# MLP tail rework: residual add moved to GpSimd, earlier loads for the next token group and for residual rows, and later accumulation adds in the last hidden chunk

A Trainium2 kernel in raw Bass, reviewed for correctness before it was run.

## The reference

~~~python
import math
import jax, jax.numpy as jnp
from jax import lax
import numpy as np
D_MODEL = 1024
BATCH = 1
SEQ = 2048
DEPTH = 1
CHUNK = 64
N_META = 16
Q_BLOCK = 128
MIX_WIDTH = D_MODEL
EPS = 1e-6
NEG = -1e30
DA_HEADS = 4
DA_WIDTH = MIX_WIDTH // 2
DA_V_DIM = DA_WIDTH // DA_HEADS
DA_HEAD_DIM = DA_V_DIM // 2
DA_QK = DA_HEADS * 2 * DA_HEAD_DIM
MLA_HEADS = 4
MLA_WIDTH = MIX_WIDTH - DA_WIDTH
MLA_V = MLA_WIDTH // MLA_HEADS
MLA_NOPE = 128
MLA_ROPE = 64
MLA_Q_RANK = D_MODEL // 4
MLA_KV_RANK = D_MODEL // 8
ROPE_THETA = 10000.0
IN_SIZES = (DA_QK, DA_QK, DA_WIDTH, MLA_Q_RANK, MLA_KV_RANK, MLA_ROPE)
IN_WIDTH = sum(IN_SIZES)
IN_SPLITS = tuple(int(s) for s in np.cumsum(IN_SIZES)[:-1])
D_FF = 4 * D_MODEL
kernel_name = "hymba_diffattn_mla_sandwich_block"
def _rms(x, g):
    xf = x.astype(jnp.float32)
    y = xf * lax.rsqrt(jnp.mean(xf * xf, axis=-1, keepdims=True) + EPS)
    return (y * g.astype(jnp.float32)).astype(x.dtype)
def _chunk_ids(pos):
    return jnp.where(pos < N_META, 0, (pos - N_META) // CHUNK + 1)
def _chunk_mask(qpos, kpos):
    return _chunk_ids(kpos)[None, :] <= _chunk_ids(qpos)[:, None]
def _sweep_query_blocks(fn, qs, L):
    n_blk = -(-L // Q_BLOCK)
    Lp = n_blk * Q_BLOCK
    def prep(q):
        b, h, _, d = q.shape
        q = jnp.pad(q, ((0, 0), (0, 0), (0, Lp - L), (0, 0)))
        return jnp.moveaxis(q.reshape(b, h, n_blk, Q_BLOCK, d), 2, 0)
    qpos = jnp.arange(Lp, dtype=jnp.int32).reshape(n_blk, Q_BLOCK)
    out = lax.map(lambda a: fn(a[0], *a[1]), (qpos, tuple(prep(q) for q in qs)))
    nb, b, h, qb, dv = out.shape
    out = jnp.moveaxis(out, 0, 2).reshape(b, h, Lp, dv)
    return out[:, :, :L]
def _rope_tables(L):
    inv_freq = 1.0 / (ROPE_THETA ** (jnp.arange(0, MLA_ROPE, 2, dtype=jnp.float32) / MLA_ROPE))
    ang = jnp.arange(L, dtype=jnp.float32)[:, None] * inv_freq[None, :]
    return jnp.cos(ang), jnp.sin(ang)
def _rope(x, cos, sin):
    half = x.shape[-1] // 2
    x1, x2 = x[..., :half], x[..., half:]
    c = cos.astype(x.dtype)
    s = sin.astype(x.dtype)
    return jnp.concatenate([x1 * c - x2 * s, x2 * c + x1 * s], axis=-1)
def _diff_attention(q, k, v, lq1, lk1, lq2, lk2, g_sub, lambda_init):
    B, L, _ = q.shape
    q = q.reshape(B, L, DA_HEADS, 2, DA_HEAD_DIM).transpose(0, 2, 1, 3, 4)
    k = k.reshape(B, L, DA_HEADS, 2, DA_HEAD_DIM).transpose(0, 2, 1, 3, 4)
    q1, q2 = q[..., 0, :], q[..., 1, :]
    k1, k2 = k[..., 0, :], k[..., 1, :]
    v = v.reshape(B, L, DA_HEADS, DA_V_DIM).transpose(0, 2, 1, 3)
    f32 = jnp.float32
    lam = (jnp.exp(jnp.sum(lq1.astype(f32) * lk1.astype(f32)))
           - jnp.exp(jnp.sum(lq2.astype(f32) * lk2.astype(f32))) + lambda_init)
    slopes = 2.0 ** (-8.0 * jnp.arange(1, DA_HEADS + 1, dtype=f32) / DA_HEADS)
    scale = DA_HEAD_DIM ** -0.5
    kpos = jnp.arange(L, dtype=jnp.int32)
    def blk(qp, q1b, q2b):
        mask = _chunk_mask(qp, kpos)
        dist = jnp.abs(qp[:, None] - kpos[None, :]).astype(f32)
        bias = jnp.where(mask[None], -slopes[:, None, None] * dist[None], NEG)
        s1 = jnp.einsum('bhqd,bhkd->bhqk', q1b, k1).astype(f32) * scale + bias
        s2 = jnp.einsum('bhqd,bhkd->bhqk', q2b, k2).astype(f32) * scale + bias
        a = jax.nn.softmax(s1, axis=-1) - lam * jax.nn.softmax(s2, axis=-1)
        return jnp.einsum('bhqk,bhkv->bhqv', a.astype(v.dtype), v)
    o = _sweep_query_blocks(blk, (q1, q2), L)
    o = _rms(o, g_sub) * (1.0 - lambda_init)
    return o.transpose(0, 2, 1, 3).reshape(B, L, DA_WIDTH)
def _mla(cq, ckv, kr, g_q, w_q_up, g_kv, w_kv_up, cos, sin):
    B, L, _ = cq.shape
    q = (_rms(cq, g_q) @ w_q_up).reshape(B, L, MLA_HEADS, MLA_NOPE + MLA_ROPE)
    q_nope = q[..., :MLA_NOPE]
    q_rope = _rope(q[..., MLA_NOPE:], cos[:, None, :], sin[:, None, :])
    kv = (_rms(ckv, g_kv) @ w_kv_up).reshape(B, L, MLA_HEADS, MLA_NOPE + MLA_V)
    k_nope, v = kv[..., :MLA_NOPE], kv[..., MLA_NOPE:]
    k_rope = _rope(kr, cos, sin)
    q = jnp.concatenate([q_nope, q_rope], axis=-1).transpose(0, 2, 1, 3)
    k = jnp.concatenate(
        [k_nope, jnp.broadcast_to(k_rope[:, :, None, :], (B, L, MLA_HEADS, MLA_ROPE))],
        axis=-1).transpose(0, 2, 1, 3)
    v = v.transpose(0, 2, 1, 3)
    scale = (MLA_NOPE + MLA_ROPE) ** -0.5
    kpos = jnp.arange(L, dtype=jnp.int32)
    def blk(qp, qb):
        bias = jnp.where(_chunk_mask(qp, kpos), 0.0, NEG).astype(jnp.float32)
        s = jnp.einsum('bhqd,bhkd->bhqk', qb, k).astype(jnp.float32) * scale + bias
        p = jax.nn.softmax(s, axis=-1)
        return jnp.einsum('bhqk,bhkv->bhqv', p.astype(v.dtype), v)
    o = _sweep_query_blocks(blk, (q,), L)
    return o.transpose(0, 2, 1, 3).reshape(B, L, MLA_WIDTH)
def setup_inputs(seed: int = 0) -> dict:
    key = jax.random.key(seed)
    ks = jax.random.split(key, 24)
    f32 = jnp.float32
    def nrm(k, shape, scale):
        return jax.random.normal(k, shape, f32) * scale
    def gain(k, shape):
        return 1.0 + 0.02 * jax.random.normal(k, shape, f32)
    return {
        "x": nrm(ks[0], (BATCH, SEQ, D_MODEL), 1.0),
        "meta_tokens": nrm(ks[1], (N_META, D_MODEL), 1.0),
        "g_attn_pre": gain(ks[2], (DEPTH, D_MODEL)),
        "w_in": nrm(ks[3], (DEPTH, D_MODEL, IN_WIDTH), D_MODEL ** -0.5),
        "da_lambda_q1": nrm(ks[4], (DEPTH, DA_HEAD_DIM), 0.1),
        "da_lambda_k1": nrm(ks[5], (DEPTH, DA_HEAD_DIM), 0.1),
        "da_lambda_q2": nrm(ks[6], (DEPTH, DA_HEAD_DIM), 0.1),
        "da_lambda_k2": nrm(ks[7], (DEPTH, DA_HEAD_DIM), 0.1),
        "g_da_sub": gain(ks[8], (DEPTH, DA_V_DIM)),
        "g_mla_q": gain(ks[9], (DEPTH, MLA_Q_RANK)),
        "w_mla_q_up": nrm(ks[10], (DEPTH, MLA_Q_RANK, MLA_HEADS * (MLA_NOPE + MLA_ROPE)), MLA_Q_RANK ** -0.5),
        "g_mla_kv": gain(ks[11], (DEPTH, MLA_KV_RANK)),
        "w_mla_kv_up": nrm(ks[12], (DEPTH, MLA_KV_RANK, MLA_HEADS * (MLA_NOPE + MLA_V)), MLA_KV_RANK ** -0.5),
        "w_o": nrm(ks[13], (DEPTH, MIX_WIDTH, D_MODEL), MIX_WIDTH ** -0.5),
        "g_attn_post": gain(ks[14], (DEPTH, D_MODEL)),
        "g_mlp_pre": gain(ks[15], (DEPTH, D_MODEL)),
        "w_ff1": nrm(ks[16], (DEPTH, D_MODEL, D_FF), D_MODEL ** -0.5),
        "w_ff2": nrm(ks[17], (DEPTH, D_FF, D_MODEL), D_FF ** -0.5),
        "g_mlp_post": gain(ks[18], (DEPTH, D_MODEL)),
    }
def reference(x, meta_tokens, g_attn_pre, w_in, da_lambda_q1, da_lambda_k1, da_lambda_q2,
              da_lambda_k2, g_da_sub, g_mla_q, w_mla_q_up, g_mla_kv, w_mla_kv_up, w_o,
              g_attn_post, g_mlp_pre, w_ff1, w_ff2, g_mlp_post):
    B = x.shape[0]
    meta = jnp.broadcast_to(meta_tokens.astype(x.dtype)[None], (B, N_META, D_MODEL))
    h = jnp.concatenate([meta, x], axis=1)
    L = h.shape[1]
    cos, sin = _rope_tables(L)
    for l in range(DEPTH):
        lambda_init = 0.8 - 0.6 * math.exp(-0.3 * l)
        u = _rms(h, g_attn_pre[l])
        proj = u @ w_in[l]
        q_da, k_da, v_da, cq, ckv, kr = jnp.split(proj, IN_SPLITS, axis=-1)
        y_da = _diff_attention(q_da, k_da, v_da, da_lambda_q1[l], da_lambda_k1[l],
                               da_lambda_q2[l], da_lambda_k2[l], g_da_sub[l], lambda_init)
        y_mla = _mla(cq, ckv, kr, g_mla_q[l], w_mla_q_up[l], g_mla_kv[l], w_mla_kv_up[l], cos, sin)
        mix = jnp.concatenate([y_da, y_mla], axis=-1) @ w_o[l]
        h = h + _rms(mix, g_attn_post[l])
        u = _rms(h, g_mlp_pre[l])
        f = jnp.square(jax.nn.relu(u @ w_ff1[l])) @ w_ff2[l]
        h = h + _rms(f, g_mlp_post[l])
    return h[:, N_META:]
_drawn_inputs = setup_inputs
def setup_inputs(seed=0):
    import zlib
    import numpy as np
    out = dict(_drawn_inputs(seed))
    spreads = {}
    factors = {'g_da_sub': 26.389,
     'g_mla_q': 8.0,
     'g_mla_kv': 8.0,
     'g_attn_post': 10.396,
     'g_mlp_pre': 38.593,
     'g_mlp_post': 62.882,
     'da_lambda_k1': 4.626,
     'da_lambda_q2': 4.882}
    for name, (base, spread) in spreads.items():
        noise = np.random.default_rng([zlib.crc32(name.encode()), seed]).standard_normal(out[name].shape)
        drawn = base * np.exp(spread * noise) if base else spread * noise
        out[name] = __import__('jax').numpy.asarray(drawn.astype(out[name].dtype))
    for name, factor in factors.items():
        out[name] = (out[name] * factor).astype(out[name].dtype)
    return out
~~~

## The kernel before

This version passed the check below.

Parts that the change does not touch are left out, as marked.

~~~python
import math
from contextlib import ExitStack
import numpy as np
import concourse.bass as bass
from concourse import mybir
F32 = mybir.dt.float32
F32R = mybir.dt.float32r
ALU = mybir.AluOpType
ACT = mybir.ActivationFunctionType
AX = mybir.AxisListType
P = 128
D = 1024
SEQ = 2048
META = 16
L = SEQ + META
CHUNK = 64
NT = SEQ // P
KD = D // P
EPS = 1e-6
NEG = -1e30
LOWEST = -3.0e38
DA_H, DA_HD, DA_V = 4, 64, 128
MLA_H, NOPE, ROPE, MLA_V = 4, 128, 64, 128
QR, KVR = 256, 128
DFF = 4096
DA_W = DA_H * DA_V
C_Q, C_KV, C_R = 3 * DA_W, 3 * DA_W + QR, 3 * DA_W + QR + KVR
IN_W = C_R + ROPE
LAMBDA_INIT = 0.8 - 0.6 * math.exp(-0.0)
DA_SCALE = DA_HD ** -0.5
MLA_SCALE = (NOPE + ROPE) ** -0.5
TOK_CHUNKS = [(0, META)] + [(META + 512 * i, 512) for i in range(SEQ // 512)]
EVEN_CHUNKS = [(c, min(416, L - c)) for c in range(0, L, 416)]
TILES = [(0, META)] + [(META + P * i, P) for i in range(NT)]
ds = bass.ds
def f32(ap):
    return ap.bitcast(F32)
def hold(engine, sem, value):
    engine.wait_ge(sem, value)
    engine.nop(nofuse=True)
def flat(ap):
    return ap.rearrange("a p n -> p (a n)")
class Memory:
# ... lines 44 to 50 left out
    def sb(self, name, shape, dt=F32):
        return self.ctx.enter_context(self.nc.sbuf_tensor(name, shape, dt))
    def ps(self, name, cols=512):
        return self.ctx.enter_context(self.nc.psum_tensor(name, [P, cols], F32))
    def sem(self, name):
        self.sems.append(self.nc.alloc_semaphore(name))
# ... lines 57 to 59 left out
def norm_in(nc, io, u_hi, u_lo, ident, g_col, eps, w_first):
    with ExitStack() as ctx:
        mem = Memory(nc, ctx)
        NX = 4
# ... lines 64 to 180 left out
def qk_proj(nc, io, scr, u_hi, u_lo, g_col, w_raw, cv_w):
    NM, NQ = 2 * DA_W // P, len(EVEN_CHUNKS)
# ... lines 183 to 289 left out
CV_W = 512
CV_COLS = [[(0, C_Q, QR + KVR + ROPE), (QR + KVR + ROPE, C_R + ROPE // 2, ROPE // 2), (QR + KVR + ROPE + ROPE // 2, C_R, ROPE // 2)],
           [(0, 2 * DA_W, DA_W)]]
def cv_proj(nc, io, scr, u_hi, u_lo, ident, g_col, eps, cv_w):
    W = CV_W
    NP = 4
    with ExitStack() as ctx:
# ... lines 297 to 319 left out
        N = len(TILES)
        KP = KD // NP
        with nc.Block() as block:
# ... lines 323 to 395 left out
            def _(dve):
# ... lines 397 to 401 left out
                def normalise(n):
# ... lines 403 to 412 left out
                    if n >= 2:
                        dve.wait_ge(cT_ready, n - 1)
                    dve.tensor_tensor(cn[0:rows, u, kr:kr + ROPE], tmp[0:rows, u, 0], tmp[0:rows, u, 1], ALU.add)
                    dve.tensor_tensor(cn[0:rows, u, swapped:swapped + ROPE], tmp[0:rows, u, 0], tmp[0:rows, u, 1], ALU.add)
                    dve.wait_ge(rstd_ready, n + 1)
                    dve.tensor_scalar(cn[0:rows, u, 0:QR], ps[u][0:rows, 0:QR], rstd[0:rows, u, 0:1], None, ALU.mult)
# ... lines 419 to 466 left out
def mla_up(nc, io, scr):
    NQF, NR = MLA_H * NOPE, MLA_H * ROPE
    WQ = NQF + 2 * NR
    WKV = MLA_H * (NOPE + MLA_V)
    KQ = QR // P
    HALF = ROPE // 2
    PIECES = [(0, META + 512)] + [(META + 512 * q, 512) for q in range(1, SEQ // 512)]
    with ExitStack() as ctx:
# ... lines 475 to 484 left out
        NS = 8
        out = mem.sb("mu_out", [P, NS, 512])
        NB = 8
# ... lines 488 to 506 left out
        Q_AT = 8
# ... lines 508 to 520 left out
        def before(last):
            return max((i for i, b in enumerate(first_banks) for w in range(2 if jobs[i][1] == "rope" else 1)
                        if b + w <= last - NB), default=None)
        def take(engine, who, i):
            if i >= NS:
                engine.wait_ge(stored[i % NS], 16 * (i // NS))
            if who != "pool":
                engine.wait_ge(sums_ready, i + 1)
            rows, cols = size(jobs[i])
            return out[0:rows, i % NS, 0:cols], ps[first_banks[i] % NB][0:rows, 0:cols]
        with nc.Block() as block:
# ... lines 532 to 574 left out
            def _(pool):
# ... lines 576 to 580 left out
                for i in range(len(jobs)):
                    if takers[i] == "pool":
                        r = ropes[i]
                        dst, _ = take(pool, "pool", i)
                        pool.wait_ge(rot_ready, 2 * r + 2)
                        pool.tensor_tensor(dst, rot[:, r % 2, 0], rot[:, r % 2, 1], ALU.add).then_inc(taken["pool"], 1)
            @block.scalar
            def _(act):
# ... lines 589 to 653 left out
def row_chunks(i):
    width = META + P * (i + 1)
    n = -(-width // 512)
    step = -(-width // n // 4) * 4
    return [(c, min(step, width - c)) for c in range(0, width, step)]
def attention(nc, io, scr, ident, da, work=None):
    name = "da" if da else "ml"
    H = DA_H if da else MLA_H
    COMPS = 2 if da else 1
    NG = NT // 4
    scale = DA_SCALE if da else MLA_SCALE
    NKB = 4 if da else 2
    with ExitStack() as ctx:
# ... lines 667 to 669 left out
        NQB = 2 if da else 3
# ... lines 671 to 677 left out
        NPT = 8
        NTB = 3
# ... lines 680 to 692 left out
        NSB = 4
# ... lines 694 to 717 left out
        NCH = len(chunks)
        tiles_of = lambda g: 1 + 4 * (g + 1)
        NKT = sum(tiles_of(g) for g in range(NG))
        kt_base = [sum(tiles_of(a) for a in range(g)) for g in range(NG)]
        KEY_LOADS = 4
        START_LOADS = 1 + (KEY_LOADS if da else 3)
        Q_LOADS = 2 if da else 3
        KEY_PIECES = [(0, GROUP0_W)] + [(GROUP0_W + 512 * q, 512) for q in range(NG - 1)]
# ... lines 726 to 752 left out
        def first_chunk(i):
            return min(n for n, chunk in enumerate(chunks) if chunk[0] == i)
        SPLITS = {}
        if not da:
            SPLITS = {first_chunk(0): [("split_q", 0, 1)], first_chunk(6): [("split_q", 0, 2)],
# ... lines 758 to 766 left out
        def head_steps():
            steps = []
            for p, rows_part in enumerate(row_steps(row_steps([])[1])[0]):
# ... lines 770 to 774 left out
                for at, turn in enumerate(turns):
                    body_steps.append(turn)
                    while done < min(at - 1, (at + 1) * (len(made) - put_off) // len(turns)):
                        body_steps.append(made[done])
                        done += 1
# ... lines 780 to 801 left out
        PHASES = (((0, 1), ((1, 3),), 0.2, 7), ((2,), ((0, 0), (0, 1)), 0.15, 7), ((3,), ((0, 2),), 0.2, 7))
        SCALE_AFTER, END_AFTER = (2, 5) if da else (2, 2)
        STEPS = head_steps()
        def walk(h, pair, u, handlers, back=(0, 1)):
            for kind, b, *args in STEPS:
                if b in back and kind in handlers:
                    handlers[kind](h - b if b else h, *args, u=u ^ b, pair=None if b else pair)
        def heads(engine, handlers):
            walk(0, 0, 0, handlers, (0,))
            with engine.Fori(0, H // 2 - 1) as j:
                walk(2 * j + 1, j, 1, handlers)
                walk(2 * j + 2, j + 1, 0, handlers)
# ... lines 814 to 819 left out
        BY_DVE = [not da and at % 2 == 1 for at in range(NKT)]
# ... lines 821 to 831 left out
        def last_user(n, slots):
            return max(a for a in range(NKT) if a % slots == n)
        def slot_free(engine, h, n):
            if n >= NPT:
                engine.wait_ge(pv_done, NKT * h + n - NPT + 1)
            elif not (isinstance(h, int) and h == 0):
                engine.wait_ge(pv_done, NKT * (h - 1) + last_user(n, NPT) + 1)
        with nc.Block() as block:
            @block.sync
# ... lines 841 to 993 left out
            def _(dve):
                def chunk(h, n, pair, u):
# ... lines 996 to 1010 left out
                    dve.tensor_tensor_reduce(out=comp_row(i, c, u)[:, k0:k0 + w], in0=ps_s[n % NSB][:, 0:w],
                                             in1=bias[:, u if da else 0, b0:b0 + w], scale=1.0, scalar=LOWEST,
                                             op0=ALU.add, op1=ALU.max,
                                             accum_out=mx[:, i % 2, c, nth:nth + 1]).then_inc(scores_read, 1)
                    if k0 + w == META + P * (i + 1):
                        dve.wait_ge(scores_read, NCH * h + n + 1)
                        dve.tensor_scalar(nmax_all[:, 0:nth + 1], mx[:, i % 2, c, 0:nth + 1], -scale, None, ALU.mult, ALU.min,
                                          accum_out=nmax[:, i % 2, c:c + 1]).then_inc(max_ready, 1)
                    if da and first_head and n == 1:
                        lambda_sums()
                def lambda_sums():
                    dve.wait_ge(lam_loaded, 64)
                    for j in range(2):
                        dve.tensor_tensor_reduce(out=lam_in[:, 2 * j], in0=lam_in[:, 2 * j], in1=lam_in[:, 2 * j + 1], scale=1.0,
                                                 scalar=0.0, op0=ALU.mult, op1=ALU.add, accum_out=lam[:, j:j + 1]).then_inc(lam_step, 1)
                def minus_lambda():
                    dve.wait_ge(lam_exp, 2)
                    dve.tensor_tensor(lam[:, 2:3], lam[:, 1:2], lam[:, 0:1], ALU.subtract).then_inc(lam_step, 1)
                    dve.wait_ge(lam_step, 3)
                    dve.tensor_scalar(lam[:, 3:4], lam[:, 2:3], -LAMBDA_INIT, None, ALU.add).then_inc(lam_step, 1)
                    dve.wait_ge(lam_step, 4)
                def invert(h, i, u, **at):
# ... lines 1033 to 1036 left out
                def end(h, i, u, **at):
# ... lines 1038 to 1048 left out
                    dve.scalar_tensor_tensor(out=row(i, u), in0=comp_row(i, 1, u), scalar=inv2[:, i % 2:i % 2 + 1], in1=row(i, u),
                                             op0=ALU.mult, op1=ALU.add).then_inc(probs_ready, 1)
                def copy(h, g, t, **at):
                    n = kt_base[g] + t
# ... lines 1053 to 1137 left out
def mix_out(nc, io, scr, res_hi, res_lo, work, ident, w1_raw, g_pre):
    NRES = res_hi.shape[2] // P
    with ExitStack() as ctx:
# ... lines 1141 to 1166 left out
        stat_step = mem.sem("mo_stat_step")
        post_ready, h_ready, hn_ready, hT_ready = (mem.sem(f"mo_{s}_ready") for s in ("post", "h", "hn", "hT"))
        u_hi_ready, u_lo_ready = mem.sem("mo_u_hi_ready"), mem.sem("mo_u_lo_ready")
        h_stored = [mem.sem(f"mo_h_stored{u}") for u in range(2)]
        u_stored = [mem.sem(f"mo_u_stored{u}") for u in range(2)]
        def steps(engine, body):
            for s in range(4):
                body(s, s % 2, s // 2, True, s >= 2, True, True)
            with engine.Fori(2, NRES // 2 + 1) as j:
                for u in range(2):
                    body(2 * j + u, u, j, True, True, False, True)
            for s in range(NRES + 2, NRES + 4):
                body(s, s % 2, s // 2, True, True, False, False)
            with engine.Fori(NRES // 2 + 2, NT // 2) as j:
                for u in range(2):
                    body(2 * j + u, u, j, True, True, False, False)
            for s in range(NT, NT + 2):
                body(s, s % 2, s // 2, False, True, False, False)
        W_FIRST = 2
# ... lines 1186 to 1189 left out
        with nc.Block() as block:
# ... lines 1191 to 1293 left out
            def _(dve):
# ... lines 1295 to 1297 left out
                def body(s, u, nth, prep, post, first, stays):
                    if post:
                        if not first:
                            dve.wait_ge(h_stored[u], 16 * (nth - 1))
                            dve.wait_ge(hn_ready, s - 3)
                        dve.wait_ge(stat_step, 6 * (s - 2) + 3)
                        dve.scalar_tensor_tensor(out=h[:, u], in0=ps_m[u][:, :], scalar=stat[:, u, 2:3], in1=g_post[:, :],
                                                 op0=ALU.mult, op1=ALU.mult).then_inc(post_ready, 1)
                        dve.wait_ge(x_loaded[u], 16 * nth)
                        dve.wait_ge(post_ready, s - 1)
                        dve.tensor_tensor(h[:, u], h[:, u], xres[:, u], ALU.add).then_inc(h_ready, 1)
                    if prep:
                        dve.wait_ge(y_rstd_ready, s + 1)
                        dve.tensor_tensor(y[:, u, 0:DA_H], y[:, u, 0:DA_H], y_rstd[:, :].rearrange("p (f t) -> p f t", f=DA_H),
                                          ALU.mult).then_inc(y_normed, 1)
                        dve.wait_ge(y_hi_ready, s + 1)
                        dve.tensor_tensor(y_lo[:, u], y[:, u], f32(y_hi[:, u]), ALU.subtract).then_inc(y_lo_ready, 1)
                    if post:
                        dve.wait_ge(u_hi_ready, s - 1)
                        to_hi, to_lo = u_place(s, u, stays)
                        dve.tensor_tensor(to_lo, ps_t[:, :].rearrange("p (k t) -> p k t", k=KD), f32(to_hi),
                                          ALU.subtract).then_inc(u_lo_ready, 1)
                    if isinstance(s, int) and s == 0:
                        for k in range(W_FIRST, KD):
                            split_w(k)
                for k in range(W_FIRST):
                    split_w(k)
                dve.wait_ge(const_loaded, 16)
                steps(dve, body)
            @block.tensor
            def _(pe):
                pe.wait_ge(const_set, 2)
                def product(s, u, half):
                    cols = slice(512 * half, 512 * half + 512)
                    for k in range(KD):
                        if isinstance(s, int) and s == 1 and half == 0:
                            pe.wait_ge(w_lo_ready, k + 1)
                        for i, (a, w) in enumerate(((y_hi, w_hi), (y_hi, w_lo), (y_lo, w_hi))):
                            m = pe.matmul(ps_m[1 - u][:, cols], a[:, 1 - u, k], w[:, k, cols],
                                          start=k == 0 and i == 0, stop=k == KD - 1 and i == 2)
                    return m
                def body(s, u, nth, prep, post, first, stays):
                    has_product = not isinstance(s, int) or 1 <= s <= NT
                    if has_product:
                        pe.wait_ge(y_lo_ready, s)
                        if not isinstance(s, int) or s >= 3:
                            pe.wait_ge(post_ready, s - 2)
                        product(s, u, 0)
                    if prep:
                        pe.wait_ge(sq_ready, s + 1)
                        pe.matmul(ps_r[:, :], ones[:, :], sq[:, :], start=True, stop=True).then_inc(mean_ready, 1)
                    if has_product:
                        product(s, u, 1).then_inc(mix_ready, 1)
                    if post:
                        pe.wait_ge(hn_ready, s - 1)
                        if not (isinstance(s, int) and s == 2):
                            pe.wait_ge(u_lo_ready, s - 2)
                        for k in range(KD):
                            m = pe.transpose(ps_t[:, k * P:(k + 1) * P], hn[:, u, k * P:(k + 1) * P], ident[:, :])
                        m.then_inc(hT_ready, 1)
                steps(pe, body)
def w1_rows(io):
    return io.w_ff1.rearrange("a (k p) n -> p (a k) n", p=P)
def mlp(nc, io, scr, u_hi, u_lo, w1_raw, g_pre, work):
    GT = u_hi.shape[2]
    NGR = SEQ // GT
    assert GT == D
    TG = GT // P
    NM = DFF // P
    NC = NM // 2
    with ExitStack() as ctx:
        mem = Memory(nc, ctx)
        hid_hi = mem.sb("ff_hid_hi", [P, 4, GT], F32R)
        hid_lo = mem.sb("ff_hid_lo", [P, 4, GT], F32R)
        acc = mem.sb("ff_acc", [P, TG, D])
        w1_hi = mem.sb("ff_w1_hi", [P, 2, KD, P], F32R)
        w1_lo = mem.sb("ff_w1_lo", [P, 2, KD, P], F32R)
        relu, square, w2_raw, g_post = (work[:, j] for j in range(4))
        w2_hi = mem.sb("ff_w2_hi", [P, 4, D], F32R)
        w2_lo = mem.sb("ff_w2_lo", [P, 4, D], F32R)
        h_in = mem.sb("ff_h_in", [P, 2, D])
        eps = mem.sb("ff_eps", [P, 1])
        stat = mem.sb("ff_stat", [P, 3])
        ps1 = [mem.ps(f"ff_ps1_{i}", GT) for i in range(2)]
        ps2 = [mem.ps(f"ff_ps2_{i}", D) for i in range(2)]
        post_gain_loaded, eps_set = mem.sem("ff_post_gain_loaded"), mem.sem("ff_eps_set")
        u_loaded = [mem.sem(f"ff_u_loaded{k}") for k in range(KD)]
        w1_loaded, w1_gained, w1_hi_ready, w1_lo_ready = (mem.sem(f"ff_w1_{s}") for s in ("loaded", "gained", "hi_ready", "lo_ready"))
        w2_loaded, w2_hi_ready, w2_lo_ready = (mem.sem(f"ff_w2_{s}") for s in ("loaded", "hi_ready", "lo_ready"))
        pre_ready, relu_ready, square_ready = (mem.sem(f"ff_{s}_ready") for s in ("pre", "relu", "square"))
        hid_hi_ready, hid_lo_ready = mem.sem("ff_hid_hi_ready"), mem.sem("ff_hid_lo_ready")
        part_ready, part_added = mem.sem("ff_part_ready"), mem.sem("ff_part_added")
        stat_step = mem.sem("ff_stat_step")
        post_ready, out_ready = mem.sem("ff_post_ready"), mem.sem("ff_out_ready")
        h_loaded = [mem.sem(f"ff_h_loaded{u}") for u in range(2)]
        out_stored = [mem.sem(f"ff_out_stored{t}") for t in range(TG)]
        w1_v = w1_rows(io)
        def chunk_steps(engine, body, peeled=2):
            body(0, 0)
            body(1, 1)
            end = NC if peeled == 2 else NC - 2
            with engine.Fori(0, (end - 2) // 2) as j:
                body(2 * j + 2, 0)
                body(2 * j + 3, 1)
            for c in range(end, NC):
                body(c, c % 2)
        with nc.Block() as block:
            @block.sync
            def _(sp):
                def load_w1(G, m):
                    static = isinstance(m, int)
                    hold(sp, w1_lo_ready, NM * G + m)
                    col = (m % NM) * P if static else m * P
                    sp.dma_start(w1_raw[:, :, :], w1_v[:, :, ds(col, P)]).then_inc(w1_loaded, 16)
                def load_w2(G, m):
                    if not (isinstance(m, int) and NM * G + m == 0):
                        hold(sp, w2_lo_ready, NM * G + m)
                    sp.dma_start(w2_raw, flat(io.w_ff2[:, ds(m * P, P), :])).then_inc(w2_loaded, 16)
                def load_u(G):
                    for k in range(KD):
                        for src, dst in ((scr.u_hi, u_hi), (scr.u_lo, u_lo)):
                            sp.dma_start(f32(dst[:, k]), src[:, k, (G - 1) * GT:G * GT]).then_inc(u_loaded[k], 16)
                def load_h(n):
                    sp.dma_start(h_in[:, n % 2], scr.h[n * P:(n + 1) * P, :]).then_inc(h_loaded[n % 2], 16)
                load_w1(0, 1)
                sp.dma_start(g_post, io.g_mlp_post.broadcast_to([P, D])).then_inc(post_gain_loaded, 16)
                load_h(0)
                for G in range(NGR):
                    load_w2(G, 0)
                    load_w1(G, 2)
                    with sp.Fori(1, NM - 2) as m:
                        load_w2(G, m)
                        load_w1(G, m + 2)
                    for m in range(NM - 2, NM):
                        load_w2(G, m)
                        if G < NGR - 1:
                            load_w1(G, m + 2)
                    if G < NGR - 1:
                        sp.wait_ge(pre_ready, NM * (G + 1))
                        load_u(G + 1)
                    for t in range(TG):
                        n = TG * G + t
                        if n + 1 < TG * NGR:
                            if n:
                                sp.wait_ge(out_ready, n)
                            load_h(n + 1)
                        sp.wait_ge(out_ready, n + 1)
                        sp.dma_start(io.out[0, n * P:(n + 1) * P, :], acc[:, t]).then_inc(out_stored[t], 16)
                for t in range(TG):
                    sp.wait_ge(out_stored[t], 16 * NGR)
            @block.gpsimd
            def _(pool):
                def gain(n):
                    pool.wait_ge(w1_loaded, 16 * n)
                    pool.tensor_tensor(w1_raw[:, :, :], w1_raw[:, :, :], g_pre[:, :].unsqueeze(2).broadcast_to([P, KD, P]),
                                       ALU.mult).then_inc(w1_gained, 1)
                pool.memset(eps[:, :], EPS).then_inc(eps_set, 1)
                gain(1)
                for G in range(NGR):
                    def body(c, u):
                        for e in range(2):
                            n = NM * G + 2 * c + e
                            if not (isinstance(n, int) and n == 0):
                                pool.wait_ge(hid_lo_ready, n)
                            pool.wait_ge(relu_ready, n + 1)
                            pool.tensor_tensor(square, relu, relu, ALU.mult).then_inc(square_ready, 1)
                            if not (isinstance(n, int) and n + 2 >= NM * NGR):
                                gain(n + 2)
                    chunk_steps(pool, body, 4)
            @block.scalar
            def _(act):
                def split_w1(n, slot):
                    if not (isinstance(n, int) and n == 0):
                        act.wait_ge(w1_gained, n)
                    if not (isinstance(n, int) and n < 2):
                        act.wait_ge(pre_ready, n - 1)
                    act.activation(w1_hi[:, slot], w1_raw[:, :, :], ACT.Copy).then_inc(w1_hi_ready, 1)
                act.preload_act_table_set("natural_log_exp_and_others")
                split_w1(0, 0)
                split_w1(1, 1)
                act.wait_ge(eps_set, 1)
                for G in range(NGR):
                    def body(c, u):
                        for e in range(2):
                            n = NM * G + 2 * c + e
                            act.wait_ge(w2_loaded, 16 * n + 16)
                            if not (isinstance(n, int) and n < 4):
                                act.wait_ge(part_ready, TG * (NC * G + c - 1))
                            act.activation(w2_hi[:, 2 * u + e], w2_raw, ACT.Copy).then_inc(w2_hi_ready, 1)
                            act.wait_ge(pre_ready, n + 1)
                            if not (isinstance(n, int) and n == 0):
                                act.wait_ge(square_ready, n)
                                act.wait_ge(hid_hi_ready, n)
                            act.activation(relu, ps1[e][:, :], ACT.Relu).then_inc(relu_ready, 1)
                            act.wait_ge(relu_ready, n + 1)
                            act.activation(hid_hi[:, 2 * u + e], relu, ACT.Square).then_inc(hid_hi_ready, 1)
                            if not (isinstance(n, int) and n + 2 >= NM * NGR):
                                split_w1(n + 2, e)
                    chunk_steps(act, body, 4)
                    for t in range(TG):
                        n = TG * G + t
                        act.wait_ge(part_added, TG * NC * (G + 1) - TG + t + 1)
                        if n:
                            act.wait_ge(post_ready, n)
                        act.activation(relu, acc[:, t], ACT.Square, accum_out=stat[:, 0:1]).then_inc(stat_step, 1)
                        act.wait_ge(stat_step, 3 * n + 1)
                        act.activation(stat[:, 1:2], stat[:, 0:1], ACT.Ln, bias=eps[:, :], scale=1.0 / D).then_inc(stat_step, 1)
                        act.wait_ge(stat_step, 3 * n + 2)
                        act.activation(stat[:, 2:3], stat[:, 1:2], ACT.Exp, scale=-0.5).then_inc(stat_step, 1)
            @block.vector
            def _(dve):
                def split_w1(n, slot):
                    dve.wait_ge(w1_hi_ready, n + 1)
                    dve.tensor_tensor(w1_lo[:, slot], w1_raw[:, :, :], f32(w1_hi[:, slot]), ALU.subtract).then_inc(w1_lo_ready, 1)
                def add(G, c, t):
                    dve.wait_ge(part_ready, TG * (NC * G + c) + t + 1)
                    if isinstance(c, int) and c == 0:
                        if G:
                            dve.wait_ge(out_stored[t], 16 * G)
                        dve.tensor_copy(acc[:, t], ps2[t % 2][:, :]).then_inc(part_added, 1)
                    else:
                        dve.wait_ge(part_added, TG * (NC * G + c - 1) + t + 1)
                        dve.tensor_tensor(acc[:, t], acc[:, t], ps2[t % 2][:, :], ALU.add).then_inc(part_added, 1)
                split_w1(0, 0)
                split_w1(1, 1)
                dve.wait_ge(post_gain_loaded, 16)
                for G in range(NGR):
                    def body(c, u):
                        for e in range(2):
                            n = NM * G + 2 * c + e
                            dve.wait_ge(w2_hi_ready, n + 1)
                            dve.tensor_tensor(w2_lo[:, 2 * u + e], w2_raw, f32(w2_hi[:, 2 * u + e]), ALU.subtract).then_inc(w2_lo_ready, 1)
                            adds = [] if isinstance(c, int) and c == 0 else list(range(TG // 2 * e, TG // 2 * (e + 1)))
                            for t in adds[:1]:
                                add(G, c - 1, t)
                            dve.wait_ge(hid_hi_ready, n + 1)
                            dve.wait_ge(square_ready, n + 1)
                            dve.tensor_tensor(hid_lo[:, 2 * u + e], square, f32(hid_hi[:, 2 * u + e]),
                                              ALU.subtract).then_inc(hid_lo_ready, 1)
                            for t in adds[1:3]:
                                add(G, c - 1, t)
                            if not (isinstance(n, int) and n + 2 >= NM * NGR):
                                split_w1(n + 2, e)
                            for t in adds[3:]:
                                add(G, c - 1, t)
                    chunk_steps(dve, body, 4)
                    add(G, NC - 1, 0)
                    for t in range(TG):
                        if t + 1 < TG:
                            add(G, NC - 1, t + 1)
                        n = TG * G + t
                        dve.wait_ge(stat_step, 3 * n + 3)
                        dve.scalar_tensor_tensor(out=acc[:, t], in0=acc[:, t], scalar=stat[:, 2:3], in1=g_post,
                                                 op0=ALU.mult, op1=ALU.mult).then_inc(post_ready, 1)
                        dve.wait_ge(h_loaded[n % 2], 16 * (n // 2) + 16)
                        dve.wait_ge(post_ready, n + 1)
                        dve.tensor_tensor(acc[:, t], acc[:, t], h_in[:, n % 2], ALU.add).then_inc(out_ready, 1)
            @block.tensor
            def _(pe):
                def hidden(G, c, e):
                    n = NM * G + 2 * c + e
                    pe.wait_ge(w1_lo_ready, n + 1)
                    if not (isinstance(n, int) and n < 2):
                        pe.wait_ge(relu_ready, n - 1)
                    for half in range(2):
                        cols = slice(512 * half, 512 * half + 512)
                        for k in range(KD):
                            if G and isinstance(c, int) and c == e == half == 0:
                                pe.wait_ge(u_loaded[k], 32 * G)
                            for i, (w, a) in enumerate(((w1_hi, u_hi), (w1_hi, u_lo), (w1_lo, u_hi))):
                                m = pe.matmul(ps1[e][:, cols], w[:, e, k], a[:, k, cols],
                                              start=k == 0 and i == 0, stop=k == KD - 1 and i == 2)
                    m.then_inc(pre_ready, 1)
                def part(G, c, u, t):
                    n = TG * (NC * G + c) + t
                    if not (isinstance(n, int) and n < 2):
                        pe.wait_ge(part_added, n - 1)
                    if t == 0:
                        pe.wait_ge(w2_lo_ready, NM * G + 2 * c + 2)
                        pe.wait_ge(hid_lo_ready, NM * G + 2 * c + 2)
                    for half in range(2):
                        cols = slice(512 * half, 512 * half + 512)
                        for e in range(2):
                            for i, (a, w) in enumerate(((hid_hi, w2_hi), (hid_hi, w2_lo), (hid_lo, w2_hi))):
                                m = pe.matmul(ps2[t % 2][:, cols], a[:, 2 * u + e, t * P:(t + 1) * P], w[:, 2 * u + e, cols],
                                              start=e == 0 and i == 0, stop=e == 1 and i == 2)
                    m.then_inc(part_ready, 1)
                for G in range(NGR):
                    def body(c, u):
                        last = isinstance(c, int) and c == NC - 1
                        for e in range(2):
                            hidden(G, c, e)
                            if last and e == 0:
                                continue
                            if not (isinstance(c, int) and c == 0):
                                for t in range(0 if last else TG // 2 * e, TG // 2 * (e + 1)):
                                    part(G, c - 1, 1 - u, t)
                    chunk_steps(pe, body, 4)
                    for t in range(TG):
                        part(G, NC - 1, 1, t)
class Arrays:
    pass
SCRATCH = {
    "qk_hi": (8, P, L), "qk_lo": (8, P, L),
    "c_hi": (P, 4, L), "c_lo": (P, 4, L),
    "v": (L, DA_W), "mv": (L, MLA_H * MLA_V),
    "mq": (MLA_H, P, SEQ), "mqr": (2, P, SEQ),
    "mk": (MLA_H, P, L),
    "yT": (8, P, SEQ),
    "u_hi": (P, KD, SEQ // 2), "u_lo": (P, KD, SEQ // 2),
    "h": (SEQ, D),
}
def build(nc, ins, out):
    io, scr = Arrays(), Arrays()
    (io.x, io.meta, io.g_attn_pre, io.w_in, io.lam_q1, io.lam_k1, io.lam_q2, io.lam_k2, io.g_da_sub, io.g_mla_q,
     io.w_q_up, io.g_mla_kv, io.w_kv_up, io.w_o, io.g_attn_post, io.g_mlp_pre, io.w_ff1, io.w_ff2, io.g_mlp_post,
     io.ident, io.trig_tm, io.trig_fm, io.bias) = ins
    io.out = out
    (scr.qk_hi, scr.qk_lo, scr.c_hi, scr.c_lo, scr.v, scr.mv, scr.mq, scr.mqr, scr.mk, scr.yT, scr.u_hi, scr.u_lo,
     scr.h) = (nc.dram_tensor(f"scr_{n}", s, F32).ap() for n, s in SCRATCH.items())
    with ExitStack() as ctx:
        mem = Memory(nc, ctx)
        u_hi = mem.sb("u_hi", [P, KD, L], F32R)
        u_lo = mem.sb("u_lo", [P, KD, L], F32R)
        ident = mem.sb("ident", [P, P])
        g_col = mem.sb("g_col", [P, KD])
        eps = mem.sb("eps", [P, 1])
        cv_w = mem.sb("cv_w", [P, KD, CV_W])
        with nc.sbuf_tensor("qk_w_raw", [P, 2, KD, P], F32) as qk_w:
            norm_in(nc, io, u_hi, u_lo, ident, g_col, eps, qk_w)
            qk_proj(nc, io, scr, u_hi, u_lo, g_col, qk_w, cv_w)
        cv_proj(nc, io, scr, u_hi, u_lo, ident, g_col, eps, cv_w)
    mla_up(nc, io, scr)
    with ExitStack() as ctx:
        mem = Memory(nc, ctx)
        ident = mem.sb("late_ident", [P, P])
        attention(nc, io, scr, ident, True)
        work = mem.sb("work", [P, DA_H, D])
        attention(nc, io, scr, ident, False, work)
        u_hi = mem.sb("ff_u_hi", [P, KD, SEQ // 2], F32R)
        u_lo = mem.sb("ff_u_lo", [P, KD, SEQ // 2], F32R)
        w1_raw = mem.sb("ff_w1_raw", [P, KD, P])
        g_pre = mem.sb("ff_g_pre", [P, KD])
        mix_out(nc, io, scr, u_hi, u_lo, work, ident, w1_raw, g_pre)
        mlp(nc, io, scr, u_hi, u_lo, w1_raw, g_pre, work)
def constants():
    inv_freq = (1.0 / (np.float32(10000.0) ** (np.arange(0, ROPE, 2, dtype=np.float32) / np.float32(ROPE)))).astype(np.float32)
    ang = np.arange(L, dtype=np.float32)[:, None] * inv_freq[None, :]
    cos, sin = np.cos(ang).astype(np.float32), np.sin(ang).astype(np.float32)
    trig_tm = np.stack([np.concatenate([cos, cos], 1), np.concatenate([-sin, sin], 1)], 1)
    trig_fm = np.ascontiguousarray(np.tile(trig_tm[META:].transpose(2, 1, 0), (2, 1, 1)))
    p, c = np.arange(P)[:, None], np.arange(L)[None, :]
# ... lines 1650 to 1657 left out
INPUTS = ["x", "meta_tokens", "g_attn_pre", "w_in", "da_lambda_q1", "da_lambda_k1", "da_lambda_q2", "da_lambda_k2", "g_da_sub",
          "g_mla_q", "w_mla_q_up", "g_mla_kv", "w_mla_kv_up", "w_o", "g_attn_post", "g_mlp_pre", "w_ff1", "w_ff2", "g_mlp_post"]
COLUMNS = ("g_attn_pre", "g_da_sub", "g_mla_q", "g_mla_kv", "g_mlp_pre")
# ... lines 1661 to 1666 left out
def kernel(**inputs):
# ... lines 1668 to 1671 left out
    ins = [nc.dram_tensor(f"in_{n}", a.shape, mybir.dt.from_np(a.dtype), kind="ExternalInput").ap() for n, a in arrays.items()]
    out = nc.dram_tensor("out", (1, SEQ, D), F32, kind="ExternalOutput").ap()
# ... lines 1674 to 1677 left out
~~~

## The change

The change shortens the end of each token group in `mlp`. The final `acc + h_in` moves from the Vector engine to GpSimd through a shared `add_h`, and only the very last tile stays on Vector. The sync engine prefetches two residual tiles at the start, keeps two ahead after that, and issues the next group's first `w2` and third `w1` loads before it drains the current group's outputs. In the last chunk at `e == 0`, Vector does the `hid_lo` and `w1` splits before the accumulation adds, because TensorE produces those partial sums only after both hidden products.

~~~diff
--- before.py
+++ after.py
@@ -1391,8 +1391,12 @@
         post_ready, out_ready = mem.sem("ff_post_ready"), mem.sem("ff_out_ready")
         h_loaded = [mem.sem(f"ff_h_loaded{u}") for u in range(2)]
         out_stored = [mem.sem(f"ff_out_stored{t}") for t in range(TG)]
         w1_v = w1_rows(io)
+        def add_h(engine, n):
+            engine.wait_ge(h_loaded[n % 2], 16 * (n // 2) + 16)
+            engine.wait_ge(post_ready, n + 1)
+            engine.tensor_tensor(acc[:, n % TG], acc[:, n % TG], h_in[:, n % 2], ALU.add).then_inc(out_ready, 1)
         def chunk_steps(engine, body, peeled=2):
             body(0, 0)
             body(1, 1)
             end = NC if peeled == 2 else NC - 2
@@ -1421,11 +1425,12 @@
                     sp.dma_start(h_in[:, n % 2], scr.h[n * P:(n + 1) * P, :]).then_inc(h_loaded[n % 2], 16)
                 load_w1(0, 1)
                 sp.dma_start(g_post, io.g_mlp_post.broadcast_to([P, D])).then_inc(post_gain_loaded, 16)
                 load_h(0)
+                load_h(1)
+                load_w2(0, 0)
+                load_w1(0, 2)
                 for G in range(NGR):
-                    load_w2(G, 0)
-                    load_w1(G, 2)
                     with sp.Fori(1, NM - 2) as m:
                         load_w2(G, m)
                         load_w1(G, m + 2)
                     for m in range(NM - 2, NM):
@@ -1434,15 +1439,15 @@
                             load_w1(G, m + 2)
                     if G < NGR - 1:
                         sp.wait_ge(pre_ready, NM * (G + 1))
                         load_u(G + 1)
+                        load_w2(G + 1, 0)
+                        load_w1(G + 1, 2)
                     for t in range(TG):
                         n = TG * G + t
-                        if n + 1 < TG * NGR:
-                            if n:
-                                sp.wait_ge(out_ready, n)
-                            load_h(n + 1)
                         sp.wait_ge(out_ready, n + 1)
+                        if n + 2 < TG * NGR:
+                            load_h(n + 2)
                         sp.dma_start(io.out[0, n * P:(n + 1) * P, :], acc[:, t]).then_inc(out_stored[t], 16)
                 for t in range(TG):
                     sp.wait_ge(out_stored[t], 16 * NGR)
             @block.gpsimd
@@ -1463,8 +1468,10 @@
                             pool.tensor_tensor(square, relu, relu, ALU.mult).then_inc(square_ready, 1)
                             if not (isinstance(n, int) and n + 2 >= NM * NGR):
                                 gain(n + 2)
                     chunk_steps(pool, body, 4)
+                    for n in range(TG * G, min(TG * (G + 1), TG * NGR - 1)):
+                        add_h(pool, n)
             @block.scalar
             def _(act):
                 def split_w1(n, slot):
                     if not (isinstance(n, int) and n == 0):
@@ -1527,19 +1534,20 @@
                             n = NM * G + 2 * c + e
                             dve.wait_ge(w2_hi_ready, n + 1)
                             dve.tensor_tensor(w2_lo[:, 2 * u + e], w2_raw, f32(w2_hi[:, 2 * u + e]), ALU.subtract).then_inc(w2_lo_ready, 1)
                             adds = [] if isinstance(c, int) and c == 0 else list(range(TG // 2 * e, TG // 2 * (e + 1)))
-                            for t in adds[:1]:
+                            late = isinstance(c, int) and c == NC - 1 and e == 0
+                            for t in [] if late else adds[:1]:
                                 add(G, c - 1, t)
                             dve.wait_ge(hid_hi_ready, n + 1)
                             dve.wait_ge(square_ready, n + 1)
                             dve.tensor_tensor(hid_lo[:, 2 * u + e], square, f32(hid_hi[:, 2 * u + e]),
                                               ALU.subtract).then_inc(hid_lo_ready, 1)
-                            for t in adds[1:3]:
+                            for t in [] if late else adds[1:3]:
                                 add(G, c - 1, t)
                             if not (isinstance(n, int) and n + 2 >= NM * NGR):
                                 split_w1(n + 2, e)
-                            for t in adds[3:]:
+                            for t in adds if late else adds[3:]:
                                 add(G, c - 1, t)
                     chunk_steps(dve, body, 4)
                     add(G, NC - 1, 0)
                     for t in range(TG):
@@ -1548,11 +1556,11 @@
                         n = TG * G + t
                         dve.wait_ge(stat_step, 3 * n + 3)
                         dve.scalar_tensor_tensor(out=acc[:, t], in0=acc[:, t], scalar=stat[:, 2:3], in1=g_post,
                                                  op0=ALU.mult, op1=ALU.mult).then_inc(post_ready, 1)
-                        dve.wait_ge(h_loaded[n % 2], 16 * (n // 2) + 16)
-                        dve.wait_ge(post_ready, n + 1)
-                        dve.tensor_tensor(acc[:, t], acc[:, t], h_in[:, n % 2], ALU.add).then_inc(out_ready, 1)
+                        if n == TG * NGR - 1:
+                            dve.wait_ge(out_ready, n)
+                            add_h(dve, n)
             @block.tensor
             def _(pe):
                 def hidden(G, c, e):
                     n = NM * G + 2 * c + e
~~~

## The check

The check is the build for the chip, then a run in the instruction-level simulator with its race detector on. The run must end, and the outputs must be finite and agree with the reference within bounds. The ways it can end:

A. it passes
B. a data race: two accesses to the same memory (SBUF, PSUM or DRAM) that nothing orders, a PSUM bank conflict among them
C. a semaphore race: a wait that different increments can meet, or an increment or clear that is not ordered with a wait and can change what the wait sees
D. deadlock or hang: instructions wait on each other for ever, whether the build finds the cycle, the simulator stops, or the run times out
E. NaN or inf turns up in an output or on the way
F. wrong values: finite, but they differ from the reference by more than the check allows
G. a read of memory that was never written or still holds another tile's data, or an access out of bounds
H. the build refuses the kernel: no space, an operand or instruction that the hardware rules do not allow, or a check of the builder such as low-precision accumulation
I. the chip stops the program with an error

## The review, before the run

Constants: `GT` = 1024, `NGR` = 2, `TG` = 8, `NM` = 32, `NC` = 16, so output tiles are n = 0..15.

**`out_ready`, now raised by two engines (least trust).** GpSimd runs `range(TG * G, min(TG * (G + 1), TG * NGR - 1))`, which is n = 0..7 and then 8..14, or 15 increments. Vector raises the sixteenth only after `dve.wait_ge(out_ready, n)` with n = 15. No wait can therefore be met by increments in a different order. The sync engine waits for 1..16, and every value arrives.

**`acc[:, t]`.**
- ACT squares it, and Vector scales it after `stat_step` reaches 3n+3.
- GpSimd adds after `engine.wait_ge(post_ready, n + 1)`, and the sync engine stores after `out_ready` n+1.
- In group 1 Vector overwrites it only after `dve.wait_ge(out_stored[t], 16 * G)`.
- Vector lost its own `post_ready` wait in the tail for all tiles but the last, but nothing else leaned on it. ACT waits on `post_ready` itself before it reuses `stat` and `relu`.

**`h_in` and `h_loaded`.** Tiles 0 and 1 load at the start into separate slots with separate semaphores. `load_h(n + 2)` follows `sp.wait_ge(out_ready, n + 1)`, so the reader of that slot has finished and the slot's previous load was awaited. The loads cover n = 2..9 and then 10..15, each once. The highest wait is 16·7+16 = 128, which matches eight loads per slot. The following store shares the single wait, in the issuing engine's program order, as `load_u` already does after one wait.

**Early `load_w2(1, 0)`.** It holds for `w2_lo_ready` ≥ 32, which Vector reaches at n = 31 of group 0. That split waited on `w2_hi_ready`, so both readers of `w2_raw` are done. The tail uses `work[:, 0]` and `work[:, 3]`, not `work[:, 2]`.

**Early `load_w1(1, 2)`.** This is tile 34 and it holds for `w1_lo_ready` ≥ 34. `split_w1(33)` runs in Vector's n = 31 body, before the tail. It implies ACT's copy and the gain of tile 33, so `w1_raw` is free. `gain(34)` waits for 16·34, and the load count reaches that.

**Deadlock at the group boundary.** The sync engine's new holds need only Vector's n = 31 body. That body needs loads 31 and 33, issued earlier, and parts of chunk 14. GpSimd sits in `add_h(0..7)` until Vector's eight scalings are done. Those need TensorE parts of chunk 15 and ACT's statistics, and neither needs GpSimd's group 1 work. The sync engine then frees `out_stored` before Vector's copies in chunk 1 of group 1 need it. No cycle exists.

**Vector's `late` order.**
- At n = 30 TensorE skips parts on e == 0, so chunk 14's parts follow hidden 31. Hidden 31 needs `w1_lo_ready` 32, supplied at n = 29.
- Vector now does `hid_lo(30)` and `split_w1(32)`, then adds t = 0..3. The n = 31 body adds t = 4..7, so the `part_added` sequence is unchanged.
- `split_w1(32, 0)` overwrites `w1_lo` slot 0, which hidden 30 reads. ACT's `act.wait_ge(pre_ready, n - 1)` = 31 precedes `w1_hi_ready` 33, so that read is complete.
- `hid_lo` slot 2 was last read by chunk 13. ACT waited for `part_ready` 112, which covers chunks 0..13.
- In group 1, n = 62 skips the split, and all four adds still run.
- `for t in adds if late else adds[3:]` parses as intended.

**PSUM.** TensorE's `part_added` n-1 and `relu_ready` n-1 waits still guard `ps2` and `ps1`. GpSimd touches only SBUF, as the Trainium skill's "PSUM — Partial Sum Buffer" page requires.

**Shapes and numerics.** All operands are fp32 [128, 1024], with the same in-place add in the same operand order. No memory is newly read before it is written. `scr.h` was already read from the opening of this block.

**Remaining doubt.** The end of `mix_out` is not shown, but `load_h(0)` and the other loads already depended on its stores being finished.

Chances: A 93%, B 2%, C 2%, D 1.5%, E 0.3%, F 0.5%, G 0.2%, H 0.4%, I 0.1%.

Forecast: A

## The result

The version passed the check.

## Which parts matter

Each of these was run through the same check:

- the change without its part at lines 1438 to 1467 (from `for t in range(TG):`) of the kernel before: deadlocked ("DeadlockException: Deadlock detected! / simulate(): machine quiescent with 8 timeline(s) still parked — deadlock: /   core 0 I-15547: parked on SemWait { wait: SyncWait { sync_type: semaphore, id: 126, ant_name: Some("ff_out_ready"), wait_mode: sem_ge_imm, wait_value: Some(1), wait_reg: None }, receive_overhead_ns: 0 }")
- the change without its part at lines 1541 to 1554 (from `for t in adds[3:]:`) of the kernel before: deadlocked ("DeadlockException: Deadlock detected! / simulate(): machine quiescent with 45 timeline(s) still parked — deadlock: /   core 0 I-15546: parked on SemWait { wait: SyncWait { sync_type: semaphore, id: 116, ant_name: Some("ff_w2_lo_ready"), wait_mode: sem_ge_imm, wait_value: Some(32), wait_reg: None }, receive_overhead_ns: 0 }")

## Why

**The residual add on GpSimd.** For tile n, Vector scales `acc[:, t]` and raises `post_ready`. GpSimd then passes `engine.wait_ge(post_ready, n + 1)` and raises `out_ready`, and sync stores after `sp.wait_ge(out_ready, n + 1)`. GpSimd covers tiles 0..7 and then 8..14, which is 15 increments. Vector adds the sixteenth after `dve.wait_ge(out_ready, n)` with n = 15. The count is exact, and the last increment is ordered behind the others.

The first run with a part left out confirms that GpSimd is the producer. With the `add_h(pool, n)` loop gone and Vector still limited to `n == TG * NGR - 1`, nothing raises `out_ready` for tiles 0..14. The reported wait, "ff_out_ready" at 1, matches sync's wait for tile 0. This is a missing producer, not a cycle. That run stopped there, so it does not judge the restored `load_h` order, nor the loss of the early group 1 `load_w2` and `load_w1` calls, which the same part leaves out.

**The late adds.** In group 0, take trip c = 15, e = 0, so n = 30.
- On TensorE, `hidden(G, c, e)` runs for n = 30, the parts are skipped, `hidden` runs for n = 31, and chunk 14's eight parts follow.
- On Vector in the shipped version, the `w2` split, `hid_lo` and `split_w1` come first. All four adds (t = 0..3) then run through `for t in adds if late else adds[3:]:`.

The second run lost that line. The two earlier loops were still emptied by `late`, so only t = 3 was added at n = 30.
- Vector's code order reaches `add(0, 14, 3)` with `part_added` at 112. It waits for `part_ready` = 8·14 + 3 + 1 = 116.
- TensorE's code order runs the parts t = 0 and t = 1, which need `part_added` 111 and 112 and bring `part_ready` to 114. It then stops before t = 2 at `pe.wait_ge(part_added, n - 1)`, which is 113.

Each holds what the other needs. The reported wait, "ff_w2_lo_ready" at 32, is a victim. Vector has made 31 `w2` splits and would make the 32nd in its next trip. TensorE's own wait for 32 belongs to chunk 15, which it has not reached. Sync can reach its `hold` in `load_w2(1, 0)`, because `pre_ready` is already 32. The engine is deduced from these counts; the message does not name it.

The same left-out part also restores Vector's own residual add for every tile, beside GpSimd's. The cycle came first, so the effect of adding `h_in` twice is not run.

**`h_in` slots.** `load_h(n + 2)` reuses the slot of tile n, and it stands after `sp.wait_ge(out_ready, n + 1)`. Issued before that wait, it could overwrite the residual while GpSimd reads it (not run).

**Early loads.** `load_w2(1, 0)` holds for 32 `w2` splits and `load_w1(1, 2)` for 34 `w1` splits. Vector reaches both in group 0's n = 31 body, so sync does not wait on the tail that it is about to drain.

**Reuse across groups.** Vector's first write of `acc[:, t]` in group 1 still follows `dve.wait_ge(out_stored[t], 16 * G)`.

**Not settled.** The full pass covers all of these places together. Only the two parts above were each left out in a run of their own, and no timing is shown.

## On a chip

The simulator pass does not show the speed on a chip. The Trainium skill's "SBUF — State Buffer" page says that a GpSimd instruction reading SBUF and a Vector instruction with two SBUF inputs contend for an exclusive port pair, so the moved add may stall Vector's work. No chip run is shown.

## The review in hindsight

The review was right. Its deciding steps were the count of `out_ready` increments ("15 increments", then Vector's sixteenth behind a wait for 15) and the check of the `late` order, where it stated that the `part_added` sequence is unchanged. The two runs bear on these places, though each left out other edits as well: without GpSimd's loop, sync waits for `out_ready` 1; without the catch-up form of the last loop, Vector and TensorE lock.

One link was thin. Under PSUM the review says only that TensorE's `part_added` n-1 wait still guards `ps2`. It did not work out that this same wait makes skipping the three adds t = 0..2 fatal: with `part_added` at 112, TensorE stops before part t = 2, which needs 113. The numbers were available in `part` and `add`, and they explain why the changed last loop is necessary. The conclusion was not affected.

## What to carry to other kernels

When work moves from one place to another, check both halves together: the place that stops doing it and the place that picks it up. Count the semaphore increments with real numbers afterwards, because in both runs here the half that stops, without the half that picks up, left a wait unmet. A reported parked wait may be a victim; write down each engine's position in code order and the semaphore values reached to find the actual cycle or missing producer.
